# A change to a kernel

A Trainium2 kernel in raw Bass. Each change is traced through the code before it is run; then its result is given, and at the end why.

## The inputs

From the reference program:

~~~python
D_MODEL = 1024
BATCH = 1
SEQ = 1024
DEPTH = 2
DEC_BATCH = 8
DEC_SEQ = 8
PAST_LEN = 4096
PAGE_SIZE = 128
N_MIXERS = 2
N_ATT_LAYERS = (DEPTH + 1) // 2
N_SG_LAYERS = DEPTH // 2
HEAD_DIM = 128
N_HEADS = D_MODEL // HEAD_DIM
N_KV_HEADS = 2
GROUP = N_HEADS // N_KV_HEADS
IDX_HEADS = 4
IDX_DIM = 64
IDX_SCALE = (IDX_DIM ** -0.5) * (IDX_HEADS ** -0.5)
TOPK_MAX = 256
Q_BLOCK = 64
CHUNK = 128
SG_WIDTH = D_MODEL
SG_GROUPS = 8
SG_GROUP_DIM = SG_WIDTH // SG_GROUPS
D_FF = -(-8 * D_MODEL // (3 * 256)) * 256
ATT_SIZES = (N_HEADS * HEAD_DIM, N_KV_HEADS * HEAD_DIM, N_KV_HEADS * HEAD_DIM,
             IDX_HEADS * IDX_DIM, IDX_DIM, IDX_HEADS)
ATT_IN = sum(ATT_SIZES)
ATT_SPLITS = tuple(int(c) for c in np.cumsum(ATT_SIZES)[:-1])
EPS = 1e-6
kernel_name = "dsa_gmlp_hybrid_decode_step"
_drawn_inputs = setup_inputs
def setup_inputs(seed: int = 0) -> dict:
    key = jax.random.key(seed)
    ks = jax.random.split(key, 24)
    n_pages = PAST_LEN // PAGE_SIZE
    n_used = DEC_BATCH * n_pages
    n_pool = n_used + n_used // 4
    f32 = jnp.float32
    def nrm(k, shape, scale=1.0):
        return jax.random.normal(k, shape, f32) * scale
    perm = jax.random.permutation(ks[0], n_pool)
    page_table = perm[:n_used].reshape(DEC_BATCH, n_pages).astype(jnp.int32)
    return {
        "x_prompt": nrm(ks[1], (BATCH, SEQ, D_MODEL)),
        "x_sample": nrm(ks[2], (DEC_BATCH, DEC_SEQ, D_MODEL)),
        "cache_k": nrm(ks[3], (N_ATT_LAYERS, n_pool, PAGE_SIZE, N_KV_HEADS, HEAD_DIM)),
        "cache_v": nrm(ks[4], (N_ATT_LAYERS, n_pool, PAGE_SIZE, N_KV_HEADS, HEAD_DIM)),
        "cache_kidx": nrm(ks[5], (N_ATT_LAYERS, n_pool, PAGE_SIZE, IDX_DIM)),
        "page_table": page_table,
        "norm_mix": 1.0 + nrm(ks[6], (DEPTH, D_MODEL), 0.02),
        "norm_ffn": 1.0 + nrm(ks[7], (DEPTH, D_MODEL), 0.02),
        "att_w_in": nrm(ks[8], (N_ATT_LAYERS, D_MODEL, ATT_IN), D_MODEL ** -0.5),
        "att_q_norm": 1.0 + nrm(ks[9], (N_ATT_LAYERS, HEAD_DIM), 0.02),
        "att_k_norm": 1.0 + nrm(ks[10], (N_ATT_LAYERS, HEAD_DIM), 0.02),
        "att_w_out": nrm(ks[11], (N_ATT_LAYERS, N_HEADS * HEAD_DIM, D_MODEL), (N_HEADS * HEAD_DIM) ** -0.5),
        "sg_w_in": nrm(ks[12], (N_SG_LAYERS, D_MODEL, 2 * SG_WIDTH), D_MODEL ** -0.5),
        "sg_v_norm": 1.0 + nrm(ks[13], (N_SG_LAYERS, SG_WIDTH), 0.02),
        "sg_w_s": nrm(ks[14], (N_SG_LAYERS, SG_GROUPS, CHUNK, CHUNK), CHUNK ** -0.5),
        "sg_b_s": 1.0 + nrm(ks[15], (N_SG_LAYERS, SG_GROUPS, CHUNK), 0.1),
        "sg_w_out": nrm(ks[16], (N_SG_LAYERS, SG_WIDTH, D_MODEL), SG_WIDTH ** -0.5),
        "ffn_w_gu": nrm(ks[17], (DEPTH, D_MODEL, 2 * D_FF), D_MODEL ** -0.5),
        "ffn_w_down": nrm(ks[18], (DEPTH, D_FF, D_MODEL), D_FF ** -0.5),
    }
def setup_inputs(seed=0):
    import zlib
    import numpy as np
    out = dict(_drawn_inputs(seed))
    spreads = {}
    factors = {'norm_ffn': 2.799, 'att_q_norm': 8.0, 'sg_v_norm': 7.514, 'sg_b_s': 3.913}
    for name, (base, spread) in spreads.items():
        noise = np.random.default_rng([zlib.crc32(name.encode()), seed]).standard_normal(out[name].shape)
        drawn = base * np.exp(spread * noise) if base else spread * noise
        out[name] = __import__('jax').numpy.asarray(drawn.astype(out[name].dtype))
    for name, factor in factors.items():
        out[name] = (out[name] * factor).astype(out[name].dtype)
    return out
~~~

## The kernel

This version passes the check below. Parts that the changes do not touch are left out, as marked.

~~~python
from contextlib import ExitStack
import numpy as np
import concourse.bass as bass
from concourse import mybir
F32 = mybir.dt.float32
F32R = mybir.dt.float32r
BF16 = mybir.dt.bfloat16
I32 = mybir.dt.int32
ALU = mybir.AluOpType
ACT = mybir.ActivationFunctionType
AX = mybir.AxisListType
P = 128
D = 1024
KT = D // P
SEQ = 1024
NB, NQ = 8, 8
NS = NB * NQ
TOK = SEQ + NS
PAST, PAGE = 4096, 128
PAGES = PAST // PAGE
POOL = NB * PAGES + NB * PAGES // 4
HD = 128
NH, NKV = 8, 2
GR = NH // NKV
IH, ID = 4, 64
# ... lines 26 to 28 left out
EPS = 1e-6
ATT_SCALE = HD ** -0.5
IDX_SCALE = (ID ** -0.5) * (IH ** -0.5)
# ... lines 32 to 37 stand in the diff
SP_OFF = {i: sum((j + 1) * P for j in SP_TILES if j < i) for i in SP_TILES}
SP_W = sum((j + 1) * P for j in SP_TILES)
MP_OFF = {i: sum((j + 1) * P for j in range(i)) for i in range(SEQ // P)}
MP_W = sum((j + 1) * P for j in range(SEQ // P))
SS_W = PAST + NS
UNITS = 4
UK = PAST // UNITS // P
ROWS = PAGE // UK
class Scope:
    def __init__(self, nc, name):
        self.nc, self.name, self.ctx, self.sems = nc, name, ExitStack(), []
# ... lines 49 to 55 left out
    def sb(self, name, shape, dtype=F32):
        return self.ctx.enter_context(self.nc.sbuf_tensor(f"{self.name}_{name}", shape, dtype))
    def ps(self, name, shape, dtype=F32):
        return self.ctx.enter_context(self.nc.psum_tensor(f"{self.name}_{name}", shape, dtype))
    def sem(self, name):
        s = self.ctx.enter_context(self.nc.semaphore(f"{self.name}_{name}"))
        self.sems.append(s)
        return s
    def block(self):
        return self.ctx.enter_context(self.nc.Block())
def in_pairs(eng, count, step):
    for s in range(2):
        step(s, 0, s, True)
    if count > 2:
# ... lines 70 to 102 stand in the diff
        for k in range(2, KT):
# ... lines 104 to 117 stand in the diff
            nc.vector.tensor_tensor(self.lo[:, k, :], self.scaled[k % 2], self.hi[:, k, :].bitcast(F32),
                                    ALU.subtract).then_inc(self.lo_ready, 1)
        for k in range(KT):
# ... lines 121 to 127 stand in the diff
class Weights:
    def __init__(self, S):
        self.raw, self.hi, self.lo = S.sb("w_raw", [P, 2, D]), S.sb("w_hi", [P, 2, D], F32R), S.sb("w_lo", [P, 2, D], F32R)
        self.loaded = [S.sem("w_loaded0"), S.sem("w_loaded1")]
# ... lines 132 to 152 stand in the diff
        @block.sync
        def _(sp):
            if norm:
                sp.dma_start(gain[:, :], norm[1].rearrange("(k p) -> p k", p=P)).then_inc(gain_loaded, 16)
            def load(n, r, s, first, tile=weight_tile):
                if not first:
                    sp.wait_ge(W.lo_ready, n - 1)
                tile(sp, n, W.raw[:, s, :].rearrange("p (k c) -> p k c", k=KT), W.loaded[s])
# ... lines 161 to 167 left out
        def _(act):
            def split(n, r, s, first):
                act.wait_ge(W.loaded[s], 16 * r + 16)
                if not first:
                    act.wait_ge(products, NC3 * (n - 1))
                nc.scalar.activation(W.hi[:, s, :], W.raw[:, s, :], ACT.Copy).then_inc(W.hi_ready, 1)
            def drain(n, r, s):
                if evacuate == "add":
                    return
                for c, (a, w) in enumerate(CHUNKS):
                    act.wait_ge(products, NC3 * n + c + 1)
# ... lines 179 to 195 left out
        def _(dve):
            def split(n, r, s):
                dve.wait_ge(W.hi_ready, n + 1)
                nc.vector.tensor_tensor(W.lo[:, s, :], W.raw[:, s, :], W.hi[:, s, :].bitcast(F32),
                                        ALU.subtract).then_inc(W.lo_ready, 1)
            def drain(n, r, s):
                if evacuate != "add":
                    return
                for c, (a, w) in enumerate(CHUNKS):
                    dve.wait_ge(products, NC3 * n + c + 1)
                    nc.vector.tensor_tensor(dest[:, n, a:a + w], banks[NC3 * s + c][:, 0:w],
                                            dest[:, n, a:a + w], ALU.add).then_inc(evacuated, 1)
            split(0, 0, 0)
            if norm:
                dve.wait_ge(gain_loaded, 16)
                N.vector(nc, dve)
            if source is not None:
                for k in range(KT):
                    dve.wait_ge(src_hi, k + 1)
                    nc.vector.tensor_tensor(lo[:, k, :], source[:, k, :], hi[:, k, :].bitcast(F32),
                                            ALU.subtract).then_inc(x_ready, 1)
            split(1, 0, 1)
            drain(0, 0, 0)
            with dve.Fori(1, count // 2) as r:
# ... lines 220 to 222 left out
                drain(2 * r, r, 0)
            drain(count - 1, count // 2 - 1, 1)
        @block.tensor
# ... lines 226 to 236 stand in the diff
                    for k in range(KT):
                        for j, (part, m) in enumerate(W.parts(s)):
                            last = nc.tensor.matmul(banks[NC3 * s + c][:, 0:w], part[:, k * P:(k + 1) * P],
                                                    x_parts[m][:, k, a:a + w],
                                                    start=(k == 0 and j == 0), stop=(k == KT - 1 and j == 2))
                    last.then_inc(products, 1)
            in_pairs(pe, count, step)
def ffn_stage(nc, name, xT, x_parts, gain_dram, w_gu, w_down, g):
    R = FT // 2
    hi, lo = x_parts
    gu = w_gu.rearrange("(k p) (n c) -> n p k c", p=P, c=P)
    dn = w_down.rearrange("(r t p) (h n) -> r h p t n", t=2, p=P, h=2)
# ... lines 249 to 260 stand in the diff
        chunks_before = lambda r: 12 + 36 * (r - 1)
        tiles_before = lambda r: 4 + 6 * (r - 1)
        drained_before = lambda r: 6 + 30 * (r - 1)
# ... lines 264 to 266 left out
        def _(sp):
            sp.dma_start(gain[:, :], gain_dram.rearrange("(k p) -> p k", p=P)).then_inc(gain_loaded, 16)
            def load(n, s, src, wait, k=KT):
                if wait:
                    sp.wait_ge(W.lo_ready, n - 1)
                sp.dma_start(W.raw[:, s, :].rearrange("p (k c) -> p k c", k=k), src).then_inc(W.loaded[s], 16)
# ... lines 273 to 326 left out
        def _(dve):
# ... lines 328 to 354 left out
            dve.wait_ge(gain_loaded, 16)
# ... lines 356 to 375 left out
            with dve.Fori(2, R) as r:
                rnd(r)
            split(tiles_before(R) + 1, 1)
            down(R, 0, chunks_before(R))
            down(R, 1, chunks_before(R))
# ... lines 381 to 388 stand in the diff
                    free(3 * j + c)
                    for k in range(KT):
                        for q, (part, m) in enumerate(W.parts(j)):
                            last = nc.tensor.matmul(banks[3 * j + c][:, 0:w], part[:, k * P:(k + 1) * P],
                                                    x_parts[m][:, k, a:a + w],
                                                    start=(k == 0 and q == 0), stop=(k == KT - 1 and q == 2))
                    last.then_inc(products, 1)
            def down(n, h, free):
                pe.wait_ge(W.lo_ready, n + 1)
                for e in range(12):
                    o, (a, w) = e // 3, CHUNKS[e % 3]
                    free(12 * h + e)
                    for t in range(2):
                        for q, (part, m) in enumerate(W.parts(h)):
                            last = nc.tensor.matmul(banks[e % 6][:, 0:w], part[:, t * 512 + o * P:t * 512 + (o + 1) * P],
# ... lines 404 to 411 stand in the diff
                n, d = tiles_before(r), drained_before(r)
                for j in range(2):
                    wide(n + j, j, lambda e: pe.wait_ge(drained, d - 6 + e + 1))
# ... lines 415 to 418 left out
                for j in range(2):
                    wide(n + 4 + j, j, lambda e: pe.wait_ge(drained, d + 18 + e + 1))
# ... lines 421 to 423 left out
def load_stage(nc, x_prompt, x_sample, xT, g):
    TILES = SEQ // P
    with Scope(nc, "load") as S:
# ... lines 427 to 429 left out
        zeroed, consts, turned, copied = S.sem("zeroed"), S.sem("consts"), S.sem("turned"), S.sem("copied")
# ... lines 431 to 434 left out
        def _(sp):
            def load(n, r, s, first):
                if not first:
# ... lines 438 to 440 left out
            sp.wait_ge(turned, 2 * (TILES - 1))
            sp.dma_start(x_nat[0:NS, 0, :], xs).then_inc(loaded[0], 16)
        @block.gpsimd
        def _(pool):
            nc.gpsimd.memset(g["ones"][:, :], 1.0).then_inc(zeroed, 1)
            nc.gpsimd.memset(g["eps"][:, :], EPS).then_inc(zeroed, 1)
            nc.gpsimd.memset(g["ident"][:, :], 0.0).then_inc(zeroed, 1)
            nc.gpsimd.memset(g["identb"][:, :], 0.0).then_inc(zeroed, 1)
            pool.wait_ge(zeroed, 4)
            for m in (g["ident"], g["identb"]):
                nc.gpsimd.affine_select(out=m[:, :], in_=m[:, :], compare_op=ALU.not_equal, fill=1.0, base=0,
                                        pattern=[[-1, P]], channel_multiplier=1).then_inc(consts, 1)
        @block.tensor
        def _(pe):
            pe.wait_ge(consts, 2)
            def step(n, r, s, first, rows=P):
                pe.wait_ge(loaded[s], 16 * r + 16)
                for h in range(2):
                    if not first:
                        pe.wait_ge(copied, 2 * (n - 2) + h + 1)
                    for q in range(4):
                        k = 4 * h + q
                        last = nc.tensor.transpose(tr[2 * s + h][:, q * P:q * P + rows],
                                                   x_nat[0:rows, s, k * P:(k + 1) * P], g["ident"][0:rows, 0:rows])
                    last.then_inc(turned, 1)
# ... lines 466 to 468 left out
        def _(dve):
            def step(n, r, s, first, rows=P):
                for h in range(2):
                    dve.wait_ge(turned, 2 * n + h + 1)
                    nc.vector.tensor_copy(xT[:, 4 * h:4 * h + 4, n * P:n * P + rows] if isinstance(n, int)
                                          else xT[:, 4 * h:4 * h + 4, bass.ds(n * P, rows)],
                                          tr[2 * s + h][:, :].rearrange("p (q t) -> p q t", q=4)[:, :, 0:rows]
                                          ).then_inc(copied, 1)
            in_pairs(dve, TILES, step)
            step(TILES, TILES // 2, 0, False, NS)
def store_stage(nc, xT, y_prompt, y_sample, g):
# ... lines 480 to 482 left out
    with Scope(nc, "store") as S:
# ... lines 484 to 487 left out
        rows = lambda n: P if n < TILES - 1 else NS
        block = S.block()
        @block.tensor
        def _(pe):
            for n in range(TILES):
                for h in range(2):
                    if n >= 2:
                        pe.wait_ge(copied, 2 * (n - 2) + h + 1)
                    for q in range(4):
                        last = nc.tensor.transpose(tr[2 * (n % 2) + h][0:rows(n), q * P:(q + 1) * P],
                                                   xT[:, 4 * h + q, n * P:n * P + rows(n)], g["ident"][:, :])
                    last.then_inc(turned, 1)
# ... lines 500 to 512 left out
                sp.dma_start(yp[n] if n < TILES - 1 else ys, y_nat[0:rows(n), n % 2, :]).then_inc(stored[n % 2], 16)
            for s in range(2):
                sp.wait_ge(stored[s], 16 * ((TILES + 1 - s) // 2))
# ... lines 516 to 523 stand in the diff
        def _(sp):
            sp.dma_start(gain[:, :], gain_dram.rearrange("(k p) -> p k", p=P)).then_inc(gain_loaded, 16)
        @block.scalar
        def _(act):
            N.scalar(nc, act)
# ... lines 529 to 532 left out
        def _(dve):
            dve.wait_ge(gain_loaded, 16)
            N.vector(nc, dve)
def mix_stage(nc, uv, x_parts, w_s, b_s, sgv_out, g):
    hi, lo = x_parts
    TILES = SEQ // P
    steps = [(t, h) for t in range(TILES + 1) for h in range(2)]
    with Scope(nc, "mix") as S:
        ws_nat, wsT = S.sb("ws_nat", [P, KT, P]), S.sb("wsT", [P, KT, P])
        ws_small = S.sb("ws_small", [NS, KT, NS])
        bias, bias_small = S.sb("bias", [1, KT, P]), S.sb("bias_small", [1, KT, NB, NQ])
# ... lines 544 to 549 left out
        gated, hi_ready, lo_ready, stored = S.sem("gated"), S.sem("hi_ready"), S.sem("lo_ready"), S.sem("stored")
        rows = lambda t: P if t < TILES else NS
# ... lines 552 to 578 left out
        def _(pe):
            pe.wait_ge(ws_loaded, 16 * (2 + NB))
            for h in range(2):
                for q in range(4):
                    last = nc.tensor.transpose(mx[h][:, q * P:(q + 1) * P], ws_nat[:, 4 * h + q, :], g["ident"][:, :])
                last.then_inc(ws_turned, 1)
            def turn(i):
# ... lines 586 to 588 left out
                for q in range(4):
                    last = nc.tensor.transpose(tr[i % 2][0:rows(t), q * P:(q + 1) * P],
                                               uv[:, KT + 4 * h + q, t * P:t * P + rows(t)], g["ident"][:, :])
                last.then_inc(turned, 1)
            def mix(i):
# ... lines 594 to 598 left out
                for q in range(4):
# ... lines 600 to 604 left out
                    last = nc.tensor.matmul(out, g["ones"][0:1, :], row, start=False, stop=True)
# ... lines 606 to 614 left out
        def _(act):
# ... lines 616 to 621 left out
            def high(i):
# ... lines 623 to 625 left out
                nc.scalar.activation(hi[sl], uv[sl], ACT.Copy).then_inc(hi_ready, 1)
# ... lines 627 to 632 left out
        def _(dve):
# ... lines 634 to 637 left out
            def low(i):
# ... lines 639 to 641 left out
                nc.vector.tensor_tensor(lo[sl], uv[sl], hi[sl].bitcast(F32), ALU.subtract).then_inc(lo_ready, 1)
            for i, (t, h) in enumerate(steps):
                sl = (slice(None), slice(4 * h, 4 * h + 4), slice(t * P, t * P + rows(t)))
                dve.wait_ge(mixed, i + 1)
                nc.vector.tensor_tensor(uv[sl], mx[i % 2][:, :].rearrange("p (q t) -> p q t", q=4)[:, :, 0:rows(t)],
                                        uv[sl], ALU.mult).then_inc(gated, 1)
                if i:
                    low(i - 1)
            low(len(steps) - 1)
def head_norm_stage(nc, proj, q_gain, k_gain, g):
# ... lines 652 to 709 stand in the diff
    with Scope(nc, "rows") as S:
        k_nat, ki_nat = S.sb("k_nat", [P, 2, NKV * HD]), S.sb("ki_nat", [P, 2, ID])
        kv_tr, i_tr = [S.ps(f"kv{i}", [P, 512]) for i in range(2)], [S.ps(f"i{i}", [P, 512]) for i in range(2)]
        turned, copied = S.sem("turned"), S.sem("copied")
        stored = [S.sem("stored0"), S.sem("stored1")]
        rows = lambda n: P if n < TILES - 1 else NS
        block = S.block()
        @block.tensor
        def _(pe):
            for n in range(TILES):
# ... lines 720 to 723 left out
                    nc.tensor.transpose(kv_tr[n % 2][0:r, q * P:(q + 1) * P], proj[:, KTILE + q, sl], g["ident"][:, :])
                nc.tensor.transpose(i_tr[n % 2][0:r, 0:ID], proj[0:ID, KITILE, sl], g["ident"][0:ID, 0:ID])
                nc.tensor.transpose(i_tr[n % 2][0:r, ID:ID + IH], proj[0:IH, WITILE, sl],
                                    g["ident"][0:IH, 0:IH]).then_inc(turned, 1)
# ... lines 728 to 750 left out
def score_stage(nc, proj, wi_nat, cache_kidx, page_table, unit_row, Sp, Ss, g):
# ... lines 752 to 759 left out
    NT = PAST // P
    with Scope(nc, "score") as S:
# ... lines 762 to 773 left out
        part = [S.ps(f"part{i}", [P, 512]) for i in range(2)]
        wb = S.ps("wb", [P, 512])
        pt_loaded, rows_ready = S.sem("pt_loaded"), S.sem("rows_ready")
        iota_ready, idx_ready = S.sem("iota_ready"), S.sem("idx_ready")
        kx_loaded = [S.sem("kx_loaded0"), S.sem("kx_loaded1")]
        products, relu_ready, summed = S.sem("products"), S.sem("relu_ready"), S.sem("summed")
# ... lines 780 to 829 left out
            nc.tensor.matmul(wb[:, 0:NS * IH], g["ones"][0:IH, :], w_row[:, :, :, :].rearrange("p b q h -> p (b q h)"),
                             start=True, stop=True).then_inc(wb_ready, 1)
# ... lines 832 to 936 left out
        chain, counted, zeroed, sel_ready, masks = (S.sem(n) for n in ("chain", "counted", "zeroed", "sel_ready", "masks"))
# ... lines 938 to 998 left out
def prompt_attention_stage(nc, proj, v_nat, mp, g):
    steps = [(i, h) for i in range(SEQ // P) for h in range(NH)]
    n_steps = len(steps)
    width = lambda s: (steps[s][0] + 1) * P
# ... lines 1003 to 1007 left out
    with Scope(nc, "patt") as S:
        prob, probT = S.sb("prob", [P, 2, SEQ]), S.sb("probT", [P, 2, SEQ])
        top, ntop, total, rtotal = (S.sb(n, [P, 2]) for n in ("top", "ntop", "total", "rtotal"))
# ... lines 1011 to 1018 left out
        def _(pe):
            def scores(s):
# ... lines 1021 to 1023 left out
                for a in range(0, width(s), 512):
# ... lines 1025 to 1027 left out
                    last = nc.tensor.matmul(sc[s % 2][:, a:a + w], g["identb"][:, :], mp[:, MP_OFF[i] + a:MP_OFF[i] + a + w],
# ... lines 1029 to 1031 left out
            for s, (i, h) in enumerate(steps):
# ... lines 1033 to 1035 left out
                for j, (s2, a, n) in enumerate(groups):
# ... lines 1037 to 1040 left out
                    for t in range(n):
                        last = nc.tensor.transpose(tr[j % 2][:, t * P:(t + 1) * P], prob[:, s % 2, (a + t) * P:(a + t + 1) * P],
                                                   g["ident"][:, :])
                    last.then_inc(turned, 1)
# ... lines 1045 to 1048 left out
                for t in range(i + 1):
                    last = nc.tensor.matmul(out[s % 2][:, 0:P], v_nat[:, t, kv * HD:(kv + 1) * HD],
                                            probT[:, s % 2, t * P:(t + 1) * P], start=(t == 0), stop=(t == i))
                last.then_inc(pv_ready, 1)
        @block.vector
        def _(dve):
            def tops(s):
                e = s % 2
                dve.wait_ge(scored, s + 1)
                nc.vector.reduce_max(top[:, e:e + 1], sc[e][:, 0:width(s)], AX.X).then_inc(top_ready, 1)
# ... lines 1059 to 1065 stand in the diff
                if s + 1 < n_steps:
                    tops(s + 1)
                dve.wait_ge(exp_ready, s + 1)
                nc.vector.reciprocal(rtotal[:, e:e + 1], total[:, e:e + 1]).then_inc(rtotal_ready, 1)
                dve.wait_ge(rtotal_ready, s + 1)
                nc.vector.tensor_scalar(prob[:, e, 0:width(s)], prob[:, e, 0:width(s)], rtotal[:, e:e + 1], None,
                                        ALU.mult).then_inc(prob_ready, 1)
                if s >= 1:
                    j, hh = steps[s - 1]
                    dve.wait_ge(pv_ready, s)
                    nc.vector.tensor_copy(proj[:, QT + hh, j * P:(j + 1) * P], out[(s - 1) % 2][:, 0:P]).then_inc(out_ready, 1)
            j, hh = steps[-1]
            dve.wait_ge(pv_ready, n_steps)
            nc.vector.tensor_copy(proj[:, QT + hh, j * P:(j + 1) * P], out[(n_steps - 1) % 2][:, 0:P]).then_inc(out_ready, 1)
        @block.scalar
        def _(act):
            def exps(s):
                e = s % 2
                act.wait_ge(ntop_ready, s + 1)
                if s >= 2:
# ... lines 1086 to 1092 stand in the diff
                    exps(s + 1)
                for j, (s2, a, n) in enumerate(groups):
                    if s2 != s:
# ... lines 1096 to 1100 left out
def sample_attention_stage(nc, proj, v_nat, ms, unit_row, cache_k, cache_v, g):
# ... lines 1102 to 1104 left out
    NT = PAST // P + 1
# ... lines 1106 to 1108 left out
    with Scope(nc, "satt") as S:
        qs = S.sb("qs", [P, NB, NKV, GR, NQ])
        spread = S.sb("spread", [NS, NB, NH, NQ], BF16)
        K, V = S.sb("K", [P, 2, UW]), S.sb("V", [P, 2, UW])
        KT_ = S.sb("KT", [P, 2, 512])
        prob, probT = S.sb("prob", [P, PAST + NS]), S.sb("probT", [P, NT, P])
        o_rows = S.sb("o_rows", [P, P])
        top, ntop, total, rtotal = (S.sb(n, [P, 1]) for n in ("top", "ntop", "total", "rtotal"))
# ... lines 1117 to 1152 left out
        def _(pe):
# ... lines 1154 to 1164 left out
                    last = nc.tensor.transpose(tr[n % 2][:, q * P:(q + 1) * P], K[:, i % 2, at:at + HD], g["ident"][:, :])
# ... lines 1166 to 1176 left out
            def scores(b):
# ... lines 1178 to 1180 left out
                for n in range(QPB * b, QPB * (b + 1)):
# ... lines 1182 to 1189 left out
                    last = score(half, b, kv, KT_[:, n % 2, :], 512, use)
# ... lines 1191 to 1194 left out
                for kv in range(NKV):
                    last = score(half, b, kv, proj[:, KTILE + kv, SEQ:TOK], NS, use)
                last.then_inc(scored, 1)
            for pr in range(PAIRS):
# ... lines 1199 to 1203 left out
                for j in range(PG):
# ... lines 1205 to 1208 left out
                    for q in range(4 * j, min(4 * j + 4, NT)):
                        w = P if q < NT - 1 else NS
                        last = nc.tensor.transpose(tr[j % 2][0:w, (q % 4) * P:(q % 4 + 1) * P], prob[:, q * P:q * P + w],
# ... lines 1212 to 1216 left out
                for e in range(2 * UNITS):
# ... lines 1218 to 1220 left out
                    for kv in range(NKV):
                        r = 64 * half + 32 * kv
                        for t in range(UK):
                            last = nc.tensor.matmul(out[r:r + 32, 0:HD], probT[:, c * UK + t, r:r + 32],
                                                    V[:, i % 2, (t * NKV + kv) * HD:(t * NKV + kv + 1) * HD],
                                                    start=(c == 0 and t == 0), stop=False)
                    last.then_inc(v_used, 1)
                    if c == UNITS - 1:
                        for kv in range(NKV):
                            r = 64 * half + 32 * kv
                            last = nc.tensor.matmul(out[r:r + 32, 0:HD], probT[0:NS, NT - 1, r:r + 32],
                                                    v_nat[0:NS, SEQ // P, kv * HD:(kv + 1) * HD], start=False, stop=True)
                last.then_inc(pv_ready, 1)
                pe.wait_ge(o_ready, pr + 1)
                if pr:
                    pe.wait_ge(done, 2 * pr)
                nc.tensor.transpose(o_tr[:, 0:P], o_rows[:, :], g["ident"][:, :]).then_inc(o_turned, 1)
        @block.scalar
        def _(act):
            for h in range(NH):
                nc.scalar.activation(qs[:, :, h // GR, h % GR, :],
                                     proj[:, QT + h, SEQ:TOK].rearrange("p (b q) -> p b q", b=NB), ACT.Copy).then_inc(q_ready, 1)
            for pr in range(PAIRS):
                for n in range(2 * QPB * pr, 2 * QPB * (pr + 1)):
                    act.wait_ge(turned, n + 1)
                    b, c, t, kv = quarters[n]
                    if n >= 2:
                        b2, c2, t2, _ = quarters[n - 2]
# ... lines 1249 to 1255 stand in the diff
                    if pr:
                        act.wait_ge(pv_ready, pr)
                    lo, hi = 4 * j, min(4 * j + 4, NT)
                    rows = P if hi < NT else NS
                    nc.scalar.activation(probT[0:rows, lo:hi, :], tr[j % 2][0:rows, 0:(hi - lo) * P].rearrange(
                        "p (t r) -> p t r", r=P), ACT.Copy).then_inc(probT_ready, 1)
        @block.vector
        def _(dve):
            for pr in range(PAIRS):
                for b in (2 * pr, 2 * pr + 1):
                    half = b % 2
                    for u in range(SB):
# ... lines 1268 to 1271 left out
                        w = 512 if u < SB - 1 else NS
                        nc.vector.tensor_copy(prob[64 * half:64 * half + 64, u * 512:u * 512 + w],
                                              sc[use % 2][64 * half:64 * half + 64, 0:w]).then_inc(sc_copied, 1)
# ... lines 1275 to 1281 stand in the diff
                nc.vector.tensor_scalar(prob[:, :], prob[:, :], rtotal[:, 0:1], None, ALU.mult).then_inc(prob_ready, 1)
                dve.wait_ge(pv_ready, pr + 1)
                if pr:
                    dve.wait_ge(o_turned, pr)
                nc.vector.tensor_copy(o_rows[:, :], out[:, 0:HD]).then_inc(o_ready, 1)
                dve.wait_ge(o_turned, pr + 1)
                for half in range(2):
                    b = 2 * pr + half
                    nc.vector.tensor_copy(proj[:, QT:QT + NH, SEQ + NQ * b:SEQ + NQ * (b + 1)],
                                          o_tr[:, 64 * half:64 * half + 64].rearrange("p (h q) -> p h q", h=NH)).then_inc(done, 1)
def trunk(nc, a, o):
    with Scope(nc, "trunk") as T, nc.allow_non_contiguous_dma(reason="a few small vectors and 8 x 8 blocks"):
        g = {"ones": T.sb("ones", [P, P]), "ident": T.sb("ident", [P, P]), "identb": T.sb("identb", [P, P], BF16),
             "eps": T.sb("eps", [P, 1])}
        xT = T.sb("xT", [P, KT, TOK])
        x = lambda k: xT[:, k, :]
        def parts(S):
            return S.sb("x_hi", [P, KT, TOK], F32R), S.sb("x_lo", [P, KT, TOK], F32R)
        def tiles_of(w):
            v = w.rearrange("(k p) (n c) -> n p k c", p=P, c=P)
            return lambda eng, n, dst, sem: eng.dma_start(dst, v[n]).then_inc(sem, 16)
        load_stage(nc, a["x_prompt"], a["x_sample"], xT, g)
        with Scope(nc, "att") as A:
            proj = A.sb("proj", [P, NPROJ, TOK])
# ... lines 1306 to 1308 left out
            def last_tiles(eng, n, dst, sem):
                w = w_in.rearrange("(k p) n -> p k n", p=P)
                if n == KITILE:
                    eng.dma_start(dst[:, :, 0:ID], w[:, :, n_full:n_full + ID]).then_inc(half_loaded, 16)
                    eng.wait_ge(half_loaded, 16)
                    eng.dma_start(dst[:, :, ID:2 * ID], w[:, :, n_full:n_full + ID]).then_inc(sem, 16)
                else:
# ... lines 1316 to 1322 stand in the diff
            flat = lambda n: o[n].rearrange("a b t h d -> (a b t) (h d)") if n[0] in "kv" and "idx" not in n else \
                o[n].rearrange("a b t d -> (a b t) d")
            rows_stage(nc, proj, v_nat, wi_nat, [[flat(n + s) for n in ("k", "v", "kidx")] for s in ("_prompt", "_sample")], g)
            with Scope(nc, "masks") as M:
# ... lines 1327 to 1331 left out
                prompt_attention_stage(nc, proj, v_nat, mp, g)
                sample_attention_stage(nc, proj, v_nat, ms, unit_row, a["cache_k"][0], a["cache_v"][0], g)
            with Scope(nc, "attoutx") as X:
                linear_stage(nc, "attout", parts(X), tiles_of(a["att_w_out"][0]), KT, "add", xT, g, source=proj)
        with Scope(nc, "ffn0x") as X:
            ffn_stage(nc, "ffn0", xT, parts(X), a["norm_ffn"][0], a["ffn_w_gu"][0], a["ffn_w_down"][0], g)
        with Scope(nc, "sg") as G:
# ... lines 1339 to 1345 stand in the diff
                mix_stage(nc, uv, pr, a["sg_w_s"][0], a["sg_b_s"][0], o["sgv_sample"].rearrange("a b q d -> (a b q) d"), g)
                linear_stage(nc, "sgout", pr, tiles_of(a["sg_w_out"][0]), KT, "add", xT, g)
        with Scope(nc, "ffn1x") as X:
            ffn_stage(nc, "ffn1", xT, parts(X), a["norm_ffn"][1], a["ffn_w_gu"][1], a["ffn_w_down"][1], g)
        store_stage(nc, xT, o["y_prompt"], o["y_sample"], g)
INS = ("x_prompt", "x_sample", "cache_k", "cache_v", "cache_kidx", "page_table", "norm_mix", "norm_ffn", "att_w_in",
# ... lines 1352 to 1369 left out
~~~

## The check

Each version is built for the chip and then run in the instruction-level simulator with its race detector on. The run must end, and the outputs must be finite and agree with the reference within bounds. A version can fail by a data race, a semaphore race, a deadlock, NaN or inf, wrong values, a read of memory that it has not written, or a refusal by the build. The simulator fills memory that was never written with NaN and refuses most reads of bytes that still belong to an earlier tile.

## Change 1, to the kernel above

~~~diff
--- before.py
+++ after.py
@@ -32,6 +32,7 @@
 LOWEST = -3.0e38
 CHUNKS = ((0, 364), (364, 364), (728, 360))
 NC3 = len(CHUNKS)
+NTT = SEQ // P + 1
 QT, KTILE, VTILE, QITILE, KITILE, WITILE = 0, 8, 10, 12, 14, 15
 NPROJ = 16
 SP_TILES = tuple(range(TOPK // P, SEQ // P))
@@ -70,33 +71,65 @@
         with eng.Fori(1, count // 2) as r:
             for s in range(2):
                 step(2 * r + s, r, s, False)
+class Rstd:
+    def __init__(self, S, sums, columns, width, eps):
+        self.sums, self.width, self.eps = sums, width, eps
+        self.mean, self.root, self.y, self.a, self.r = (S.sb(n, [P, columns]) for n in
+                                                        ("mean", "root", "rinv", "newton", "rstd"))
+        self.root_ready, self.link = S.sem("root_ready"), S.sem("rstd_link")
+        self.READY = 6
+    def scalar(self, nc):
+        nc.scalar.activation(self.root[:, :], self.sums, ACT.Sqrt, bias=self.eps[:, 0:1],
+                             scale=1.0 / self.width).then_inc(self.root_ready, 1)
+    def vector(self, nc, dve):
+        nc.vector.tensor_scalar(self.mean[:, :], self.sums, 1.0 / self.width, EPS, ALU.mult, ALU.add).then_inc(self.link, 1)
+        dve.wait_ge(self.root_ready, 1)
+        nc.vector.reciprocal(self.y[:, :], self.root[:, :]).then_inc(self.link, 1)
+        dve.wait_ge(self.link, 2)
+        nc.vector.tensor_tensor(self.a[:, :], self.y[:, :], self.y[:, :], ALU.mult).then_inc(self.link, 1)
+        dve.wait_ge(self.link, 3)
+        nc.vector.tensor_tensor(self.a[:, :], self.a[:, :], self.mean[:, :], ALU.mult).then_inc(self.link, 1)
+        dve.wait_ge(self.link, 4)
+        nc.vector.tensor_scalar(self.a[:, :], self.a[:, :], -0.5, 1.5, ALU.mult, ALU.add).then_inc(self.link, 1)
+        dve.wait_ge(self.link, 5)
+        nc.vector.tensor_tensor(self.r[:, :], self.a[:, :], self.y[:, :], ALU.mult).then_inc(self.link, 1)
+def column_sums(nc, out, squares, ones):
+    for t in range(NTT):
+        a = min(t * P, TOK - P)
+        last = nc.tensor.matmul(out[:, t:t + 1], squares[:, a:a + P], ones[:, 0:1], start=True, stop=True)
+    return last
+def spread_rows(nc, out, columns, ident):
+    for t in range(NTT):
+        skip = t * P - min(t * P, TOK - P)
+        last = nc.tensor.matmul(out[:, t * P:(t + 1) * P - skip], columns[:, t:t + 1].to_broadcast([P, P]),
+                                ident[:, skip:P], start=True, stop=True)
+    return last
 class Norm:
-    def __init__(self, S, x, gain, width, ones, eps, tmp, hi=None, lo=None):
-        self.x, self.gain, self.width, self.ones, self.eps = x, gain, width, ones, eps
-        self.sq = [tmp[:, 0, :], tmp[:, 1, :]]
-        self.acc, self.root, self.scaled = tmp[:, 2, :], tmp[:, 3, :], [tmp[:, 4, :], tmp[:, 5, :]]
+    def __init__(self, S, x, gain, width, g, tmp, rows, hi=None, lo=None):
+        self.x, self.gain, self.g, self.rows = x, gain, g, rows
+        self.sq, self.acc, self.scaled = [tmp[:, 0, :], tmp[:, 1, :]], tmp[:, 2, :], [tmp[:, 3, :], tmp[:, 4, :]]
         self.hi, self.lo = hi, lo
+        self.sums = S.ps("sums", [P, 512])
+        self.rstd = Rstd(S, self.sums[:, 0:NTT], NTT, width, g["eps"])
         self.sq_ready, self.sq_added, self.sum_ready = S.sem("sq_ready"), S.sem("sq_added"), S.sem("sum_ready")
-        self.root_ready, self.rinv_ready = S.sem("root_ready"), S.sem("rinv_ready")
+        self.rows_ready = S.sem("rows_ready")
         self.scaled_ready, self.hi_ready, self.lo_ready = S.sem("scaled_ready"), S.sem("hi_ready"), S.sem("lo_ready")
     def scalar(self, nc, act):
         for k in range(KT):
             if k >= 2:
                 act.wait_ge(self.sq_added, max(1, k - 2))
             nc.scalar.activation(self.sq[k % 2], self.x(k), ACT.Square).then_inc(self.sq_ready, 1)
-        for c, (a, w) in enumerate(CHUNKS):
-            act.wait_ge(self.sum_ready, c + 1)
-            nc.scalar.activation(self.root[:, a:a + w], self.banks[c][:, 0:w], ACT.Sqrt,
-                                 bias=self.eps[:, 0:1], scale=1.0 / self.width).then_inc(self.root_ready, 1)
+        act.wait_ge(self.sum_ready, 1)
+        self.rstd.scalar(nc)
         if self.hi is not None:
             for k in range(KT):
                 act.wait_ge(self.scaled_ready, k + 1)
                 nc.scalar.activation(self.hi[:, k, :], self.scaled[k % 2], ACT.Copy).then_inc(self.hi_ready, 1)
     def tensor(self, nc, pe):
         pe.wait_ge(self.sq_added, KT - 1)
-        for c, (a, w) in enumerate(CHUNKS):
-            nc.tensor.matmul(self.banks[c][:, 0:w], self.ones[:, :], self.acc[:, a:a + w],
-                             start=True, stop=True).then_inc(self.sum_ready, 1)
+        column_sums(nc, self.sums, self.acc, self.g["ones"]).then_inc(self.sum_ready, 1)
+        pe.wait_ge(self.rstd.link, self.rstd.READY)
+        spread_rows(nc, self.rows, self.rstd.r, self.g["ident"]).then_inc(self.rows_ready, 1)
     def vector(self, nc, dve):
         dve.wait_ge(self.sq_ready, 2)
         nc.vector.tensor_tensor(self.acc, self.sq[0], self.sq[1], ALU.add).then_inc(self.sq_added, 1)
@@ -104,14 +137,13 @@
             dve.wait_ge(self.sq_ready, k + 1)
             dve.wait_ge(self.sq_added, k - 1)
             nc.vector.tensor_tensor(self.acc, self.acc, self.sq[k % 2], ALU.add).then_inc(self.sq_added, 1)
-        for c, (a, w) in enumerate(CHUNKS):
-            dve.wait_ge(self.root_ready, c + 1)
-            nc.vector.reciprocal(self.root[:, a:a + w], self.root[:, a:a + w]).then_inc(self.rinv_ready, 1)
-        dve.wait_ge(self.rinv_ready, NC3)
+        dve.wait_ge(self.sum_ready, 1)
+        self.rstd.vector(nc, dve)
+        dve.wait_ge(self.rows_ready, 1)
         if self.hi is None:
             for k in range(KT):
                 nc.vector.scalar_tensor_tensor(out=self.x(k), in0=self.x(k), scalar=self.gain[:, k:k + 1],
-                                               in1=self.root, op0=ALU.mult, op1=ALU.mult).then_inc(self.scaled_ready, 1)
+                                               in1=self.rows[:, 0:TOK], op0=ALU.mult, op1=ALU.mult).then_inc(self.scaled_ready, 1)
             return
         def low(k):
             dve.wait_ge(self.hi_ready, k + 1)
@@ -121,7 +153,7 @@
             if k >= 2:
                 dve.wait_ge(self.lo_ready, k - 1)
             nc.vector.scalar_tensor_tensor(out=self.scaled[k % 2], in0=self.x(k), scalar=self.gain[:, k:k + 1],
-                                           in1=self.root, op0=ALU.mult, op1=ALU.mult).then_inc(self.scaled_ready, 1)
+                                           in1=self.rows[:, 0:TOK], op0=ALU.mult, op1=ALU.mult).then_inc(self.scaled_ready, 1)
             if k >= 1:
                 low(k - 1)
         low(KT - 1)
@@ -132,21 +164,29 @@
         self.hi_ready, self.lo_ready = S.sem("w_hi_ready"), S.sem("w_lo_ready")
     def parts(self, s):
         return ((self.hi[:, s, :], 0), (self.hi[:, s, :], 1), (self.lo[:, s, :], 0))
+def first_tile(nc, pe, W, banks, x_parts, x_ready, products):
+    for k in range(KT):
+        pe.wait_ge(x_ready, k + 1)
+        for c, (a, w) in enumerate(CHUNKS):
+            for j, (part, m) in enumerate(W.parts(0)):
+                last = nc.tensor.matmul(banks[c][:, 0:w], part[:, k * P:(k + 1) * P], x_parts[m][:, k, a:a + w],
+                                        start=(k == 0 and j == 0), stop=(k == KT - 1 and j == 2))
+            if k == KT - 1:
+                last.then_inc(products, 1)
 def linear_stage(nc, name, x_parts, weight_tile, count, evacuate, dest, g, norm=None, load_last=None, source=None, tmp=None):
     with Scope(nc, name) as S:
         W = Weights(S)
         hi, lo = x_parts
-        banks = [S.ps(f"acc{i}", [P, 512]) for i in range(2 * NC3)]
+        acc = S.ps("acc", [P, 2 * NC3 * 512])
+        banks = [acc[:, 512 * i:512 * (i + 1)] for i in range(2 * NC3)]
         products, evacuated = S.sem("products"), S.sem("evacuated")
         gain_loaded = S.sem("gain_loaded")
         if norm:
             gain = S.sb("gain", [P, KT])
-            tmp = S.sb("norm_tmp", [P, 6, TOK]) if tmp is None else tmp
-            N = Norm(S, norm[0], gain, D, g["ones"], g["eps"], tmp, hi, lo)
-            N.banks = banks
-            x_ready, x_count = N.lo_ready, KT
+            N = Norm(S, norm[0], gain, D, g, tmp, acc[:, NC3 * 512:], hi, lo)
+            x_ready = N.lo_ready
         elif source is not None:
-            src_hi, x_ready, x_count = S.sem("src_hi"), S.sem("src_lo"), KT
+            src_hi, x_ready = S.sem("src_hi"), S.sem("src_lo")
         else:
             x_ready = None
         block = S.block()
@@ -226,11 +266,11 @@
         def _(pe):
             if norm:
                 N.tensor(nc, pe)
-                pe.wait_ge(N.root_ready, NC3)
-            if x_ready is not None:
-                pe.wait_ge(x_ready, x_count)
             def step(n, r, s, first):
                 pe.wait_ge(W.lo_ready, n + 1)
+                if isinstance(n, int) and n == 0 and x_ready is not None:
+                    first_tile(nc, pe, W, banks, x_parts, x_ready, products)
+                    return
                 for c, (a, w) in enumerate(CHUNKS):
                     if not first:
                         pe.wait_ge(evacuated, NC3 * (n - 2) + c + 1)
@@ -249,12 +289,12 @@
     with Scope(nc, name) as S:
         W = Weights(S)
         gain = S.sb("gain", [P, KT])
-        tmp = S.sb("norm_tmp", [P, 6, TOK])
+        tmp = S.sb("norm_tmp", [P, 5, TOK])
         a_hi, a_lo = S.sb("act_hi", [P, 2, TOK], F32R), S.sb("act_lo", [P, 2, TOK], F32R)
         gated = tmp[:, 0:2, :]
-        banks = [S.ps(f"acc{i}", [P, 512]) for i in range(6)]
-        N = Norm(S, lambda k: xT[:, k, :], gain, D, g["ones"], g["eps"], tmp, hi, lo)
-        N.banks = banks
+        acc = S.ps("acc", [P, 6 * 512])
+        banks = [acc[:, 512 * i:512 * (i + 1)] for i in range(6)]
+        N = Norm(S, lambda k: xT[:, k, :], gain, D, g, tmp, acc[:, NC3 * 512:], hi, lo)
         gain_loaded, products = S.sem("gain_loaded"), S.sem("products")
         silu_ready, drained = S.sem("silu_ready"), S.sem("drained")
         act_hi_ready, act_lo_ready = S.sem("act_hi_ready"), S.sem("act_lo_ready")
@@ -381,8 +421,6 @@
         @block.tensor
         def _(pe):
             N.tensor(nc, pe)
-            pe.wait_ge(N.root_ready, NC3)
-            pe.wait_ge(N.lo_ready, KT)
             def wide(n, j, free):
                 pe.wait_ge(W.lo_ready, n + 1)
                 for c, (a, w) in enumerate(CHUNKS):
@@ -404,8 +442,9 @@
                                                     (a_hi, a_lo)[m][:, t, a:a + w],
                                                     start=(t == 0 and q == 0), stop=(t == 1 and q == 2))
                     last.then_inc(products, 1)
-            for j in range(2):
-                wide(j, j, lambda e: None)
+            pe.wait_ge(W.lo_ready, 1)
+            first_tile(nc, pe, W, banks, x_parts, N.lo_ready, products)
+            wide(1, 1, lambda e: None)
             for j in range(2):
                 wide(2 + j, j, lambda e: pe.wait_ge(silu_ready, e + 1))
             with pe.Fori(1, R) as r:
@@ -516,8 +555,7 @@
 def norm_stage(nc, x, gain_dram, g):
     with Scope(nc, "vnorm") as S:
         gain = S.sb("gain", [P, KT])
-        N = Norm(S, x, gain, D, g["ones"], g["eps"], S.sb("tmp", [P, 6, TOK]))
-        N.banks = [S.ps(f"sum{i}", [P, 512]) for i in range(NC3)]
+        N = Norm(S, x, gain, D, g, S.sb("tmp", [P, 5, TOK]), S.ps("rows", [P, NC3 * 512]))
         gain_loaded = S.sem("gain_loaded")
         block = S.block()
         @block.sync
@@ -652,58 +690,47 @@
     HEADS = NH + NKV
     with Scope(nc, "hnorm") as S:
         gain = S.sb("gain", [P, 2])
-        sq, root = S.sb("sq", [P, NC3, 364]), S.sb("root", [P, NC3, 364])
-        sums = [S.ps(f"sum{i}", [P, 512]) for i in range(NC3)]
-        gain_loaded, sq_ready, sum_ready = S.sem("gain_loaded"), S.sem("sq_ready"), S.sem("sum_ready")
-        root_ready, rinv_ready, done = S.sem("root_ready"), S.sem("rinv_ready"), S.sem("done")
+        sq = S.sb("sq", [P, 2, TOK])
+        rows = [S.ps(f"rows{i}", [P, NC3 * 512]) for i in range(2)]
+        sums = S.ps("sums", [P, 512])
+        rstd = Rstd(S, sums[:, 0:HEADS * NTT], HEADS * NTT, HD, g["eps"])
+        gain_loaded, gain_ready, sq_ready, sum_ready = S.sem("gain_loaded"), S.sem("gain_ready"), S.sem("sq_ready"), S.sem("sum_ready")
+        rows_ready, done = S.sem("rows_ready"), S.sem("done")
         block = S.block()
         @block.sync
         def _(sp):
             sp.dma_start(gain[:, 0:1], q_gain.unsqueeze(1)).then_inc(gain_loaded, 16)
             sp.dma_start(gain[:, 1:2], k_gain.unsqueeze(1)).then_inc(gain_loaded, 16)
-        def heads(eng, step):
-            step(0, True, 0)
-            with eng.Fori(1, NH) as t:
-                step(t, False, 0)
-            for t in range(NH, HEADS):
-                step(t, False, 1)
         @block.scalar
         def _(act):
-            def step(t, first, which):
-                for c, (a, w) in enumerate(CHUNKS):
-                    if not first:
-                        act.wait_ge(sum_ready, NC3 * (t - 1) + c + 1)
-                    nc.scalar.activation(sq[:, c, 0:w], proj[:, t, a:a + w], ACT.Square).then_inc(sq_ready, 1)
-                for c, (a, w) in enumerate(CHUNKS):
-                    act.wait_ge(sum_ready, NC3 * t + c + 1)
-                    if not first:
-                        act.wait_ge(done, NC3 * (t - 1) + c + 1)
-                    nc.scalar.activation(root[:, c, 0:w], sums[c][:, 0:w], ACT.Sqrt, bias=g["eps"][:, 0:1],
-                                         scale=1.0 / HD).then_inc(root_ready, 1)
-            heads(act, step)
+            for t in range(HEADS):
+                if t >= 2:
+                    act.wait_ge(sum_ready, t - 1)
+                nc.scalar.activation(sq[:, t % 2, :], proj[:, t, :], ACT.Square).then_inc(sq_ready, 1)
+            act.wait_ge(sum_ready, HEADS)
+            rstd.scalar(nc)
         @block.tensor
         def _(pe):
-            def step(t, first, which):
-                for c, (a, w) in enumerate(CHUNKS):
-                    pe.wait_ge(sq_ready, NC3 * t + c + 1)
-                    if not first:
-                        pe.wait_ge(root_ready, NC3 * (t - 1) + c + 1)
-                    nc.tensor.matmul(sums[c][:, 0:w], g["ones"][:, :], sq[:, c, 0:w], start=True,
-                                     stop=True).then_inc(sum_ready, 1)
-            heads(pe, step)
+            for t in range(HEADS):
+                pe.wait_ge(sq_ready, t + 1)
+                column_sums(nc, sums[:, t * NTT:(t + 1) * NTT], sq[:, t % 2, :], g["ones"]).then_inc(sum_ready, 1)
+            pe.wait_ge(rstd.link, rstd.READY)
+            for t in range(HEADS):
+                if t >= 2:
+                    pe.wait_ge(done, t - 1)
+                spread_rows(nc, rows[t % 2], rstd.r[:, t * NTT:(t + 1) * NTT], g["ident"]).then_inc(rows_ready, 1)
         @block.vector
         def _(dve):
             dve.wait_ge(gain_loaded, 32)
-            def step(t, first, which):
-                for c, (a, w) in enumerate(CHUNKS):
-                    dve.wait_ge(root_ready, NC3 * t + c + 1)
-                    nc.vector.reciprocal(root[:, c, 0:w], root[:, c, 0:w]).then_inc(rinv_ready, 1)
-                for c, (a, w) in enumerate(CHUNKS):
-                    dve.wait_ge(rinv_ready, NC3 * t + c + 1)
-                    nc.vector.scalar_tensor_tensor(out=proj[:, t, a:a + w], in0=proj[:, t, a:a + w],
-                                                   scalar=gain[:, which:which + 1], in1=root[:, c, 0:w],
-                                                   op0=ALU.mult, op1=ALU.mult).then_inc(done, 1)
-            heads(dve, step)
+            nc.vector.tensor_scalar(gain[:, 0:1], gain[:, 0:1], ATT_SCALE, None, ALU.mult).then_inc(gain_ready, 1)
+            dve.wait_ge(sum_ready, HEADS)
+            rstd.vector(nc, dve)
+            dve.wait_ge(gain_ready, 1)
+            for t in range(HEADS):
+                which = 0 if t < NH else 1
+                dve.wait_ge(rows_ready, t + 1)
+                nc.vector.scalar_tensor_tensor(out=proj[:, t, :], in0=proj[:, t, :], scalar=gain[:, which:which + 1],
+                                               in1=rows[t % 2][:, 0:TOK], op0=ALU.mult, op1=ALU.mult).then_inc(done, 1)
 def rows_stage(nc, proj, v_nat, wi_nat, outs, g):
     (k_p, v_p, i_p), (k_s, v_s, i_s) = outs
     TILES = SEQ // P + 1
@@ -1059,7 +1086,7 @@
                 dve.wait_ge(top_ready, s + 1)
                 if s >= 2:
                     dve.wait_ge(exp_ready, s - 1)
-                nc.vector.tensor_scalar(ntop[:, e:e + 1], top[:, e:e + 1], -ATT_SCALE, None, ALU.mult).then_inc(ntop_ready, 1)
+                nc.vector.tensor_scalar(ntop[:, e:e + 1], top[:, e:e + 1], -1.0, None, ALU.mult).then_inc(ntop_ready, 1)
             tops(0)
             for s, (i, h) in enumerate(steps):
                 e = s % 2
@@ -1086,7 +1113,7 @@
                     act.wait_ge(turned, last_group[s - 2] + 1)
                     act.wait_ge(rtotal_ready, s - 1)
                 nc.scalar.activation(prob[:, e, 0:width(s)], sc[e][:, 0:width(s)], ACT.Exp, bias=ntop[:, e:e + 1],
-                                     scale=ATT_SCALE, accum_out=total[:, e:e + 1]).then_inc(exp_ready, 1)
+                                     scale=1.0, accum_out=total[:, e:e + 1]).then_inc(exp_ready, 1)
             exps(0)
             for s in range(n_steps):
                 if s + 1 < n_steps:
@@ -1249,7 +1276,7 @@
                         act.wait_ge(scored, SB * b2 + 2 * c2 + t2 + 1)
                     nc.scalar.activation(KT_[:, n % 2, :], tr[n % 2][:, :], ACT.Copy).then_inc(KT_ready, 1)
                 act.wait_ge(ntop_ready, pr + 1)
-                nc.scalar.activation(prob[:, :], prob[:, :], ACT.Exp, bias=ntop[:, 0:1], scale=ATT_SCALE,
+                nc.scalar.activation(prob[:, :], prob[:, :], ACT.Exp, bias=ntop[:, 0:1], scale=1.0,
                                      accum_out=total[:, 0:1]).then_inc(exp_ready, 1)
                 for j in range(PG):
                     act.wait_ge(p_turned, PG * pr + j + 1)
@@ -1275,7 +1302,7 @@
                 dve.wait_ge(sc_copied, 2 * SB * (pr + 1))
                 nc.vector.reduce_max(top[:, :], prob[:, :], AX.X).then_inc(top_ready, 1)
                 dve.wait_ge(top_ready, pr + 1)
-                nc.vector.tensor_scalar(ntop[:, :], top[:, :], -ATT_SCALE, None, ALU.mult).then_inc(ntop_ready, 1)
+                nc.vector.tensor_scalar(ntop[:, :], top[:, :], -1.0, None, ALU.mult).then_inc(ntop_ready, 1)
                 dve.wait_ge(exp_ready, pr + 1)
                 nc.vector.reciprocal(rtotal[:, :], total[:, :]).then_inc(rtotal_ready, 1)
                 dve.wait_ge(rtotal_ready, pr + 1)
@@ -1316,7 +1343,7 @@
                     eng.dma_start(dst[:, :, 0:IH], w[:, :, n_full + ID:n_full + ID + IH]).then_inc(sem, 16)
             with Scope(nc, "attx") as X:
                 linear_stage(nc, "attin", parts(X), tiles_of(w_in[:, 0:n_full]), NPROJ, "copy", proj, g,
-                             norm=(x, a["norm_mix"][0]), load_last=last_tiles, tmp=proj[:, 0:6, :])
+                             norm=(x, a["norm_mix"][0]), load_last=last_tiles, tmp=proj[:, 0:5, :])
             head_norm_stage(nc, proj, a["att_q_norm"][0], a["att_k_norm"][0], g)
             v_nat, wi_nat = A.sb("v_nat", [P, SEQ // P + 1, NKV * HD]), A.sb("wi_nat", [P, SEQ // P + 1, IH])
             unit_row = A.sb("unit_row", [P, NB, UNITS], I32)
@@ -1339,7 +1366,7 @@
             uv = G.sb("uv", [P, 2 * KT, TOK])
             with Scope(nc, "sgx") as X:
                 linear_stage(nc, "sgin", parts(X), tiles_of(a["sg_w_in"][0]), 2 * KT, "gelu", uv, g,
-                             norm=(x, a["norm_mix"][1]), tmp=uv[:, 0:6, :])
+                             norm=(x, a["norm_mix"][1]), tmp=uv[:, 0:5, :])
             norm_stage(nc, lambda k: uv[:, KT + k, :], a["sg_v_norm"][0], g)
             with Scope(nc, "sgy") as X:
                 pr = parts(X)
~~~

### Trace

1. Hunks in order.
   - `NTT = 9` is added.
   - `Rstd`, `column_sums` and `spread_rows` are added, and `Norm` is rewritten with a one-bank `sums` and a three-bank `rows`.
   - `first_tile` is added. `linear_stage` gets one six-bank `acc`, with `rows` in banks 3 to 5.
   - The PE waits on `root_ready` and the full `x_ready` go.
   - `ffn_stage` gets the same treatment, with `tmp` at 5 planes.
   - `norm_stage` gets `rows` and `tmp` of 5 planes.
   - `head_norm_stage` is unrolled over 10 heads, with `rows[2]`, one `sums` bank and a q gain scaled by `ATT_SCALE`.
   - Four attention lines drop `ATT_SCALE`.
   - `tmp=proj[:, 0:5, :]` and `uv[:, 0:5, :]` shrink.

2. `column_sums` shapes. For t=0, a=0; for t=4, a=512; for t=8, a=min(1024, 960)=960. Each matmul has stationary `squares[:, a:a+128]` and moving `ones[:, 0:1]`, so out[p, t] is the sum over features for token a+p. Nine columns fit one bank. Every matmul has `start=True`, which by the Trainium skill's PSUM page clears bits, not data, so earlier columns keep their sums. For the ten heads, columns 0 to 89 are used. The arithmetic holds.

3. `spread_rows`. The stationary is `columns[:, t:t+1]` broadcast, the moving operand `ident[:, skip:P]`, so out[m, n] = r[n+skip, t]. At t=8, skip=64 and the output is columns 1024:1088, holding r for tokens 960+64+n. At t=3 it is 384:512, at t=4 it is 512:640: no output crosses a 512-column bank. `rows[:, 0:TOK]` reads exactly the 1088 written columns.

4. `Rstd` chain. `link` goes 1 (mean), 2 (reciprocal), 3, 4, 5, 6, all on the Vector engine. The wait for 2 needs both mean and y; `READY = 6` is the final product. The value is y(1.5 − 0.5·y²·mean) with mean = sums/width + EPS, one Newton step. Only that engine increments `link`, and each wait needs every increment issued so far, so no other increment can satisfy it. This is closed by `dve.wait_ge(self.link, 5)` before the product.

5. Who reads `sums`, and when? In `Norm.scalar`: `act.wait_ge(self.sum_ready, 1)`, then `self.rstd.scalar(nc)` issues a Sqrt activation whose input is `self.sums`, in PSUM. In `Norm.vector`: `dve.wait_ge(self.sum_ready, 1)`, then `self.rstd.vector(nc, dve)` first issues `nc.vector.tensor_scalar(self.mean[:, :], self.sums, ...)`, also from PSUM. Both engines are released by the same increment from the last column matmul. The wait on `root_ready` comes after the mean read, so it orders only the reciprocal.
   Both reads cover `sums[:, 0:9]`, one bank, all four quadrants. Does anything separate them? No semaphore does. The Trainium skill's PSUM page says that ScalarE and VectorE on one bank × quadrant at once collide, read against read included, with wrong data and an error. The code this replaces had only ScalarE read the sum banks. This question stays open as a bank conflict.

6. Same place in `head_norm_stage`: `act.wait_ge(sum_ready, HEADS)` then `rstd.scalar(nc)`; `dve.wait_ge(sum_ready, HEADS)` then `rstd.vector`. Value 10 releases both, on columns 0 to 89 of one bank. The conflict repeats there, and in every normalisation; the first is in stage `attin`, near the start of the run.

7. Do `rows` and the second weight tile overlap in time? `rows` are banks 3 to 5, and tile n=1 writes `banks[3..5]`. `first_tile` waits up to `x_ready >= 8`. The eighth `lo_ready` comes from `low(7)`, which waits `hi_ready >= 8`, which needs `scaled_ready >= 8`, the last read of `rows`. Tile 1 is issued after that. During the scaling, PE writes banks 0 to 2 only while the Vector engine reads 3 to 5. Closed by `pe.wait_ge(x_ready, k + 1)` at k=7.

8. `first_tile` accumulation. In each bank c the single start is at k=0, j=0 and the stop at k=7, j=2; three groups are open at once, but in three separate banks. `products` rises to 3 in chunk order at k=7, as the drains expect. hi[:, k] is read after `lo_ready >= k+1`, which itself follows hi_ready. With `source`, `src_lo` serves likewise. In `ffn_stage`, `pe.wait_ge(W.lo_ready, 1)` precedes the tile; the line that splits tile 0 there is left out.

9. Scratch overlap. `tmp` is `proj[:, 0:5, :]` and tile 0's drain writes `proj[:, 0]`. Products 1 cannot occur before all eight lo parts exist, so squares, `acc` and `scaled` are finished. The FFN's `gated = tmp[:, 0:2, :]` waits on products too, as far as the printed lines show.

10. Head norm loops. sq slot: t=2 waits `sum_ready >= 1`, t=9 waits 8, which frees the same slot. rows slot: t=2 waits `done >= 1`, t=9 waits 8. PE writes `rows[(t+1) % 2]` while the Vector engine reads the other three banks. The in-place gain scale is followed by `dve.wait_ge(gain_ready, 1)`. No cycle arises: spreading needs only `link` 6.

11. Scaling. Query gain carries `ATT_SCALE` once; the exponent scale and the negated maximum become 1.0 and −1.0 in both attention stages. Additive masks are no longer scaled down, so they only become stronger. The lines that define the mask values are left out.

12. Space and operands. PSUM: 6+1, 3+1 and 6+1 banks, under 8. The new SBUF per norm is 5×9×4 = 180 bytes, and `norm_tmp` falls by a plane. `scalar_tensor_tensor` has one PSUM tensor input, `rows`, and its other input in SBUF, within the PSUM page's limit. Reading three banks in one instruction is stated as allowed on trn2.

13. Weighing. Arithmetic, slots, waits and space close. What remains is the unordered pair on `sums`: the Sqrt activation and the mean `tensor_scalar`, released together onto one PSUM bank and all quadrants, first in `attin`. The overlap is near certain on the schedule, since both start at one increment. The remaining doubt is whether a read against a read is reported by the check. The forecast is a PSUM bank conflict.

Verdict before the run: it fails with a data race (chance of passing: 39 in 100).

### Result

The version failed with a data race.

~~~text
PsumBankConflict: PSUM bank conflict (core 0): Activation READ(attin_sums) and the earlier DVE READ(attin_sums) both use PSUM bank 6, partitions 0-31, and nothing orders them: the earlier instruction is DVE instruction #27 and engine Activation is only synchronized with DVE instructions through #26.
Prior Instruction I-469 : DVE TensorScalarPtr wait:S[attin_sum_ready]>=1 out=[dt.float32@attin_mean_set:[[9, 128], [1, 9]]] in=[dt.float32@attin_sums_set:[[512, 128], [1, 9]], 0.0009765625, 0.000001] op0=AluOpType.mult reverse0=False op1=AluOpType.add reverse1=False apply_transpose=False is_tensor_scalar_addr=False is_scalar_tensor_tensor=False is_tensor_tensor_scan=False negate_second_output=False  update:S[attin_rstd_link]++1
Current Instruction I-327 : ACT Activation wait:S[attin_sum_ready]>=1 out=[dt.float32@attin_root_set:[[9, 128], [1, 9]]] in=[dt.float32@attin_sums_set:[[512, 128], [1, 9]], dt.float32@trunk_eps_set:[[1, 128], [1, 1]], 0.0009765625, 0] func=ActivationFunctionType.Sqrt  update:S[attin_root_ready]++1
~~~

## Trying a fix

Step 5 found this fault: Activation's Sqrt (I-327) and DVE's mean `tensor_scalar` (I-469) both read `attin_sums`, bank 6, after `attin_sum_ready` 1. A repair can order the two reads. Placing it in `Rstd.vector` also covers step 6's head norm and every other norm.

~~~diff
--- before.py
+++ after.py
@@ -83,6 +83,6 @@
                              scale=1.0 / self.width).then_inc(self.root_ready, 1)
     def vector(self, nc, dve):
+        dve.wait_ge(self.root_ready, 1)
         nc.vector.tensor_scalar(self.mean[:, :], self.sums, 1.0 / self.width, EPS, ALU.mult, ALU.add).then_inc(self.link, 1)
-        dve.wait_ge(self.root_ready, 1)
         nc.vector.reciprocal(self.y[:, :], self.root[:, :]).then_inc(self.link, 1)
         dve.wait_ge(self.link, 2)
~~~

`root_ready` rises when the Sqrt completes, so the mean read of `sums` follows the Activation read in every use of `Rstd`. The Sqrt waits only on `sum_ready`, so no cycle appears, and `link` still ends at 6. No space is added. The remaining risk is a second fault hidden behind this early stop, in the interleaved first tile, the FFN's left-out lines or the unscaled masks; steps 7 to 11 make that less likely. Chance of passing: 85 in 100.

The patched version passed the check.

The run confirms that ordering the two reads clears the check; the patched version was not run on a chip. The patch cures the fault: the mean read now follows the Sqrt's completion. It gives up only the overlap of those two instructions. A wait on `link` 1 before the Sqrt in `Rstd.scalar`, which would then need the engine handle, would mend it too. The same moved line serves `head_norm_stage`.

## Why change 1 failed

The rule that decides the case is the one in the Trainium skill's PSUM page: two engines may not use one PSUM bank and quadrant at the same time, even when both only read. A wait on the common producer orders each reader after the write, but not the readers among themselves. Before the change only ScalarE read the sum banks; VectorE read `root` in SBUF.

The chip is exposed too. The same page reports `PSUM_COLLISION` and mostly wrong data when such reads overlap. This kernel was not run on a chip.

The trace in hindsight. Step 5 decided it, and its reading holds. The run settled the doubt left in step 13: a read against a read is reported.

Step 12 is false in "The new SBUF per norm is 5×9×4 = 180 bytes": `head_norm_stage` passes `HEADS * NTT` = 90 columns, so there it is 5×90×4 = 1800 bytes per partition. Step 10 is too short in "spreading needs only `link` 6": from t=2 on it also waits on `done >= t - 1`. No cycle arises all the same, because that count comes from scaling head t−2, which needs only `rows_ready >= t - 1`, raised before.

Step 6's repeat in `head_norm_stage` follows from the code, but the failing run stopped before it; the patched version removes it too, since both users share `Rstd`. Steps 8, 9 and 11 lean partly on left-out lines (weight split, `gated`, mask values); the patched version passed with those parts unchanged.

To carry over. When a change adds a second engine's access, read or write, to a PSUM bank and quadrant that another engine also uses, look for what orders the two accesses, at the same addresses or not. One shared producer semaphore does not: it can release both at once.
